# Interleave kernel: two half-width output tiles merged into one full-width tile, with one store per slab

A Trainium2 kernel in Tile, reviewed for correctness before it was run.

## The reference

~~~python
import numpy as np
def setup_inputs():
    batch, seq, dim = 32, 256, 1024
    return {
        "x": np.random.randn(batch, seq, dim).astype(np.float32),
        "y": np.random.randn(batch, seq, dim).astype(np.float32),
    }
def reference(x: np.ndarray, y: np.ndarray) -> np.ndarray:
    batch, seq, dim = x.shape
    result = np.zeros((batch, seq, dim * 2), dtype=np.float32)
    result[..., 0::2] = x
    result[..., 1::2] = y
    return result.astype(np.float32)
import numpy as _np_drawn
_drawn = setup_inputs
def setup_inputs():
    _np_drawn.random.seed(255864058)
    return _drawn()
~~~

## The kernel before

This version passed the check below.

~~~python
import concourse.bass as bass
import concourse.tile as tile
from concourse import mybir
def _interleave(nc, x, y, out):
    P = 128
    W = 8192
    H = W // 2
    total = 1
    for s in x.shape:
        total *= s
    n = total // (P * W)
    assert n * P * W == total
    def rows(ap, names, k):
        flat = ap.rearrange("b s d -> (b s d)")
        return flat[k * names : (k + 1) * names].rearrange("(p w) -> p w", p=P)
    fp32 = mybir.dt.float32
    xt = [nc.alloc_sbuf_tensor(f"xt{b}", [P, W], fp32).ap() for b in (0, 1)]
    yt = [nc.alloc_sbuf_tensor(f"yt{b}", [P, W], fp32).ap() for b in (0, 1)]
    ot = [nc.alloc_sbuf_tensor(f"ot{b}", [P, W], fp32).ap() for b in (0, 1)]
    xsem = [nc.alloc_semaphore(f"xsem{b}") for b in (0, 1)]
    hsem = nc.alloc_semaphore("hsem")
    ysem = [nc.alloc_semaphore(f"ysem{b}") for b in (0, 1)]
    woven = nc.alloc_semaphore("woven")
    osem = [nc.alloc_semaphore(f"osem{b}") for b in (0, 1)]
    xs = [rows(x, P * W, k) for k in range(n)]
    ys = [rows(y, P * W, k) for k in range(n)]
    os_ = [rows(out, 2 * P * W, k) for k in range(n)]
    nc.sync.dma_start(out=xt[0][:, :H], in_=xs[0][:, :H]).then_inc(xsem[0], 16)
    nc.sync.dma_start(out=xt[0][:, H:], in_=xs[0][:, H:]).then_inc(hsem, 16)
    for k in range(n):
        b = k % 2
        if k >= 2:
            nc.sync.wait_ge(woven, 4 * (k - 2) + 3)
        if k:
            nc.sync.dma_start(out=xt[b], in_=xs[k]).then_inc(xsem[b], 16)
        if k >= 2:
            nc.sync.wait_ge(woven, 4 * (k - 2) + 4)
        nc.sync.dma_start(out=yt[b], in_=ys[k]).then_inc(ysem[b], 16)
    for k in range(n):
        b = k % 2
        for h in (0, 1):
            c = slice(h * H, (h + 1) * H)
            if h == 0:
                nc.vector.wait_ge(xsem[b], 16 * (k // 2 + 1))
            elif k == 0:
                nc.vector.wait_ge(hsem, 16)
            if k:
                nc.vector.wait_ge(osem[h], 16 * k)
            nc.vector.tensor_copy(out=ot[h][:, 0::2], in_=xt[b][:, c]).then_inc(woven, 1)
            if h == 0:
                nc.vector.wait_ge(ysem[b], 16 * (k // 2 + 1))
            nc.vector.tensor_copy(out=ot[h][:, 1::2], in_=yt[b][:, c]).then_inc(woven, 1)
    for k in range(n):
        for h in (0, 1):
            nc.scalar.wait_ge(woven, 4 * k + 2 * h + 2)
            nc.scalar.dma_start(
                out=os_[k][:, h * W : (h + 1) * W], in_=ot[h]
            ).then_inc(osem[h], 16)
    nc.scalar.wait_ge(osem[0], 16 * n)
    used = sorted(s.num for s in [*xsem, hsem, *ysem, woven, osem[0]])
    assert used == list(range(used[0], used[-1] + 1)), used
    nc.scalar.sem_clear(range(used[0], used[-1] + 1))
    nc.sync.nop(nofuse=True).wait_op(osem[1], 16 * n, "sem-ge").then_inc(
        osem[1], -16 * n
    )
def tile_interleave_kernel(tc, x, y, out):
    nc = tc.nc
    tc.close()
    tc.compile()
    _interleave(nc, x, y, out)
    blocks = nc.main_func.blocks
    for engine in (mybir.EngineType.SP, mybir.EngineType.SP):
        opening = blocks[0].instructions
        at, moved = next(
            (b, i)
            for b in blocks[1:]
            for i in b.instructions
            if i.engine == engine and i.opcode == "DMACopy"
        )
        assert not (moved.sync_info and moved.sync_info.on_wait)
        body = at.instructions
        body.remove(moved)
        gate = next(
            n
            for n, i in enumerate(opening)
            if i.engine == engine and i.opcode == "Drain"
        )
        opening.insert(gate, moved)
        at.instructions = body
        blocks[0].instructions = opening
_INS = ['x', 'y']
_OUTS = [((32, 256, 2048), 'float32')]
def kernel(**inputs):
    import numpy as _np
    import concourse.bacc as _bacc
    import concourse.tile as _tile
    from concourse import mybir as _mybir
    from concourse.bass_utils import run_bass_kernel_spmd as _run
    nc = _bacc.Bacc("TRN2", target_bir_lowering=False, num_devices=1)
    arrays, args = {}, []
    for name in _INS:
        a = _np.ascontiguousarray(inputs[name])
        if a.dtype.kind in "iu":
            a = a.astype(_np.int64)
        arrays[f"in_{name}_dram"] = a
        args.append(nc.dram_tensor(f"in_{name}_dram", a.shape, _mybir.dt.from_np(a.dtype), kind="ExternalInput").ap())
    for i, (shape, dtype) in enumerate(_OUTS):
        dt = _mybir.dt.from_np(_np.dtype(dtype))
        args.append(nc.dram_tensor(f"out_{i}_dram", shape, dt, kind="ExternalOutput").ap())
    with _tile.TileContext(nc) as tc:
        tile_interleave_kernel(tc, *args)
    r = _run(nc, [arrays], core_ids=[0])
    got = tuple(r.results[0][f"out_{i}_dram"] for i in range(len(_OUTS)))
    return got[0]
~~~

## The change

The kernel interleaves `x` and `y` element by element along the last axis, working in eight slabs of 128 × 8192 elements per input. The change replaces the two half-width output tiles with one tile `ot` of `[P, 2 * W]`, so each slab takes two full-width strided copies on the Vector engine and one 8 MiB store. This halves the number of copies and stores. The `woven` thresholds are rescaled to two increments per slab, and the store semaphores now alternate by slab parity instead of by half.

~~~diff
--- before.py
+++ after.py
@@ -15,9 +15,9 @@
         return flat[k * names : (k + 1) * names].rearrange("(p w) -> p w", p=P)
     fp32 = mybir.dt.float32
     xt = [nc.alloc_sbuf_tensor(f"xt{b}", [P, W], fp32).ap() for b in (0, 1)]
     yt = [nc.alloc_sbuf_tensor(f"yt{b}", [P, W], fp32).ap() for b in (0, 1)]
-    ot = [nc.alloc_sbuf_tensor(f"ot{b}", [P, W], fp32).ap() for b in (0, 1)]
+    ot = nc.alloc_sbuf_tensor("ot", [P, 2 * W], fp32).ap()
     xsem = [nc.alloc_semaphore(f"xsem{b}") for b in (0, 1)]
     hsem = nc.alloc_semaphore("hsem")
     ysem = [nc.alloc_semaphore(f"ysem{b}") for b in (0, 1)]
     woven = nc.alloc_semaphore("woven")
@@ -29,41 +29,33 @@
     nc.sync.dma_start(out=xt[0][:, H:], in_=xs[0][:, H:]).then_inc(hsem, 16)
     for k in range(n):
         b = k % 2
         if k >= 2:
-            nc.sync.wait_ge(woven, 4 * (k - 2) + 3)
+            nc.sync.wait_ge(woven, 2 * (k - 2) + 1)
         if k:
             nc.sync.dma_start(out=xt[b], in_=xs[k]).then_inc(xsem[b], 16)
         if k >= 2:
-            nc.sync.wait_ge(woven, 4 * (k - 2) + 4)
+            nc.sync.wait_ge(woven, 2 * (k - 2) + 2)
         nc.sync.dma_start(out=yt[b], in_=ys[k]).then_inc(ysem[b], 16)
     for k in range(n):
         b = k % 2
-        for h in (0, 1):
-            c = slice(h * H, (h + 1) * H)
-            if h == 0:
-                nc.vector.wait_ge(xsem[b], 16 * (k // 2 + 1))
-            elif k == 0:
-                nc.vector.wait_ge(hsem, 16)
-            if k:
-                nc.vector.wait_ge(osem[h], 16 * k)
-            nc.vector.tensor_copy(out=ot[h][:, 0::2], in_=xt[b][:, c]).then_inc(woven, 1)
-            if h == 0:
-                nc.vector.wait_ge(ysem[b], 16 * (k // 2 + 1))
-            nc.vector.tensor_copy(out=ot[h][:, 1::2], in_=yt[b][:, c]).then_inc(woven, 1)
+        nc.vector.wait_ge(xsem[b], 16 * (k // 2 + 1))
+        if k == 0:
+            nc.vector.wait_ge(hsem, 16)
+        else:
+            nc.vector.wait_ge(osem[1 - b], 16 * ((k - 1) // 2 + 1))
+        nc.vector.tensor_copy(out=ot[:, 0::2], in_=xt[b]).then_inc(woven, 1)
+        nc.vector.wait_ge(ysem[b], 16 * (k // 2 + 1))
+        nc.vector.tensor_copy(out=ot[:, 1::2], in_=yt[b]).then_inc(woven, 1)
     for k in range(n):
-        for h in (0, 1):
-            nc.scalar.wait_ge(woven, 4 * k + 2 * h + 2)
-            nc.scalar.dma_start(
-                out=os_[k][:, h * W : (h + 1) * W], in_=ot[h]
-            ).then_inc(osem[h], 16)
-    nc.scalar.wait_ge(osem[0], 16 * n)
+        nc.scalar.wait_ge(woven, 2 * k + 2)
+        nc.scalar.dma_start(out=os_[k], in_=ot).then_inc(osem[k % 2], 16)
+    assert n % 2 == 0
+    nc.scalar.wait_ge(osem[0], 8 * n)
     used = sorted(s.num for s in [*xsem, hsem, *ysem, woven, osem[0]])
     assert used == list(range(used[0], used[-1] + 1)), used
     nc.scalar.sem_clear(range(used[0], used[-1] + 1))
-    nc.sync.nop(nofuse=True).wait_op(osem[1], 16 * n, "sem-ge").then_inc(
-        osem[1], -16 * n
-    )
+    nc.sync.nop(nofuse=True).wait_op(osem[1], 8 * n, "sem-ge").then_inc(osem[1], -8 * n)
 def tile_interleave_kernel(tc, x, y, out):
     nc = tc.nc
     tc.close()
     tc.compile()
~~~

## The check

The check is the build for the chip, then a run in the instruction-level simulator with its race detector on. The run must end, and the outputs must be finite and agree with the reference within bounds. The ways it can end:

A. it passes
B. a data race: two accesses to the same memory (SBUF, PSUM or DRAM) that nothing orders
C. a semaphore race: a wait that different increments can meet, or an increment or clear that is not ordered with a wait and can change what the wait sees
D. deadlock or hang: instructions wait on each other for ever, whether the build finds the cycle, the simulator stops, or the run times out
E. NaN or inf turns up in an output or on the way
F. wrong values: finite, but they differ from the reference by more than the check allows
G. a read of memory that was never written or still holds another tile's data, or an access out of bounds
H. the build refuses the kernel: no space, an operand or instruction that the hardware rules do not allow, or a check of the builder such as low-precision accumulation
I. the chip stops the program with an error

## The review, before the run

The total is 8,388,608 elements and `P * W` is 1,048,576, so `n = 8`.

**Reuse of `ot` (highest risk).** There is now one output tile, so slab k must not be woven until store k-1 has finished reading.
- The Vector engine waits `osem[1 - b] >= 16 * ((k - 1) // 2 + 1)`, and the store signals `osem[k % 2]`.
- k=1 waits `osem[0] >= 16`, which is store 0. k=2 waits `osem[1] >= 16`, store 1. k=3 waits `osem[0] >= 32`, store 2. k=7 waits `osem[0] >= 64`, store 6.
- Each threshold is exactly the total after store k-1. Parity and count are right on every trip.
- Stores are fully serialised by this chain, so two stores are never in flight on one semaphore and partial DMA increments cannot satisfy a wait early.

**Store after weave.** Scalar waits `woven >= 2 * k + 2`. The x copy of slab k brings `woven` to 2k+1 and the y copy to 2k+2, so both are complete before the store is issued.

**Reloads of `xt` and `yt`.** Sync waits `2 * (k - 2) + 1` before refilling `xt[b]`, and `2 * (k - 2) + 2` before refilling `yt[b]`. These are the completions of the x and y copies of slab k-2, the last readers. The earlier load into the same buffer was already awaited through `xsem` (and `hsem` for slab 0) or `ysem` before that copy, so write-after-write is ordered too.

**First slab.** `xt[0]` arrives in two halves on `xsem[0]` and `hsem`. The full-width copy at k=0 waits for both. From k=2 on, the whole tile arrives on `xsem[0]`, reaching 32 as expected.

**Two copies into one tile.** The even and odd columns are disjoint. The earlier version already issued such a pair back to back with nothing between them at `h == 1`. Here a `ysem` wait separates them.

**Deadlock.** The loads for slabs 0 and 1 need no wait. Copies 0 release loads 2 and store 0, and store 0 releases copies 1. The chain repeats without a cycle. It loses overlap between weave and store, which costs time only.

**Ending.**
- `osem[0]` receives stores 0, 2, 4 and 6, so 64 = `8 * n`. `osem[1]` receives stores 1, 3, 5 and 7, also 64. `assert n % 2 == 0` holds.
- Before `sem_clear`, Scalar has seen `woven >= 16`. That follows the Vector engine's last waits on `xsem`, `ysem` and `osem[0]`.
- Sync's last `woven` wait (12) precedes the slab-7 y load, which precedes the last copy. Every wait on a cleared semaphore is therefore ordered before the clear, and all increments have landed.
- Sync's nop subtracts 64 from `osem[1]` after store 7. The Vector engine's last wait there is 48 at k=6, long before.
- The contiguity assertion sees the same seven semaphores in the same allocation order.

**Hoisted loads.** The first two SP DMAs are still the unwaited halves of `xt[0]`, so the block surgery is unaffected.

**Space and shapes.** `xt` and `yt` take 128 KiB per partition and `ot` takes 64 KiB, 192 KiB in all and unchanged. That fits the roughly 208 KiB given by the Trainium skill's SBUF page. Copies are 8192 elements into 8192 positions at step 2, with the last index 16383 in range.

**Layout and numerics.** Input index `P*W*k + p*W + w` maps to output `2*P*W*k + 2*W*p + 2*w`, which is `ot[p, 2w]` in slab k. The odd positions match in the same way. These are fp32 copies with no arithmetic, and every column is written before each store.

**Least trusted place.** The store row is now exactly 64 KiB per partition, where it was 32 KiB. The Trainium skill's DMA page puts the trouble at rows longer than 64 KiB with no fitting divisor. 16384 elements divide freely, so even a split gives few descriptors.

A 92%, B 2%, C 2%, D 1%, E 0.3%, F 0.7%, G 0.5%, H 1%, I 0.5%.

Forecast: A

## The result

The version passed the check.

## An earlier try

An earlier version of this change failed with a semaphore race:

~~~text
SemaphoreRace: SP (I-171) decrements semaphore 106:osem from 128 to 0 and is not ordered after Activation (I-170)'s wait for it >= 112, which this update can make false again: on hardware the wait may pass before that, after it, or never.
~~~

From that version to this one:

~~~diff
--- before.py
+++ after.py
@@ -21,7 +21,7 @@
     hsem = nc.alloc_semaphore("hsem")
     ysem = [nc.alloc_semaphore(f"ysem{b}") for b in (0, 1)]
     woven = nc.alloc_semaphore("woven")
-    osem = nc.alloc_semaphore("osem")
+    osem = [nc.alloc_semaphore(f"osem{b}") for b in (0, 1)]
     xs = [rows(x, P * W, k) for k in range(n)]
     ys = [rows(y, P * W, k) for k in range(n)]
     os_ = [rows(out, 2 * P * W, k) for k in range(n)]
@@ -42,19 +42,19 @@
         if k == 0:
             nc.vector.wait_ge(hsem, 16)
         else:
-            nc.vector.wait_ge(osem, 16 * k)
+            nc.vector.wait_ge(osem[1 - b], 16 * ((k - 1) // 2 + 1))
         nc.vector.tensor_copy(out=ot[:, 0::2], in_=xt[b]).then_inc(woven, 1)
         nc.vector.wait_ge(ysem[b], 16 * (k // 2 + 1))
         nc.vector.tensor_copy(out=ot[:, 1::2], in_=yt[b]).then_inc(woven, 1)
     for k in range(n):
         nc.scalar.wait_ge(woven, 2 * k + 2)
-        nc.scalar.dma_start(out=os_[k], in_=ot).then_inc(osem, 16)
-    nc.scalar.wait_ge(woven, 2 * n)
-    nc.scalar.wait_ge(osem, 16 * (n - 1))
-    used = sorted(s.num for s in [*xsem, hsem, *ysem, woven])
+        nc.scalar.dma_start(out=os_[k], in_=ot).then_inc(osem[k % 2], 16)
+    assert n % 2 == 0
+    nc.scalar.wait_ge(osem[0], 8 * n)
+    used = sorted(s.num for s in [*xsem, hsem, *ysem, woven, osem[0]])
     assert used == list(range(used[0], used[-1] + 1)), used
     nc.scalar.sem_clear(range(used[0], used[-1] + 1))
-    nc.sync.nop(nofuse=True).wait_op(osem, 16 * n, "sem-ge").then_inc(osem, -16 * n)
+    nc.sync.nop(nofuse=True).wait_op(osem[1], 8 * n, "sem-ge").then_inc(osem[1], -8 * n)
 def tile_interleave_kernel(tc, x, y, out):
     nc = tc.nc
     tc.close()
~~~

## Which parts matter

Each of these was run through the same check:

- the change without its part at lines 33 to 33 (from `nc.sync.wait_ge(woven, 4 * (k - 2) + 3)`) of the kernel before: deadlocked ("DeadlockException: Deadlock detected! / simulate(): machine quiescent with 3 timeline(s) still parked — deadlock: /   core 0 I-128: parked on SemWait { wait: SyncWait { sync_type: semaphore, id: 101, ant_name: Some("xsem1"), wait_mode: sem_ge_imm, wait_value: Some(32), wait_reg: None }, receive_overhead_ns: 11 }")
- the change without its part at lines 41 to 59 (from `for h in (0, 1):`) of the kernel before: was refused by the build ("IndexError: too many indices for AP: access pattern is 1-dimensional, but 2 were indexed /   line 109, in kernel: tile_interleave_kernel(tc, *args) /   line 68, in tile_interleave_kernel: _interleave(nc, x, y, out)")
- the change without its part at lines 63 to 65 (from `nc.sync.nop(nofuse=True).wait_op(osem[1], 16 * n, "sem-ge").then_inc(`) of the kernel before: deadlocked ("DeadlockException: Deadlock detected! / simulate(): machine quiescent with 1 timeline(s) still parked — deadlock: /   core 0 I-170: parked on SemWait { wait: SyncWait { sync_type: semaphore, id: 107, ant_name: Some("osem1"), wait_mode: sem_ge_imm, wait_value: Some(128), wait_reg: None }, receive_overhead_ns: 0 }")

## Why

**`ot` is one buffer, and each reuse waits for the store before it.** With `n = 8`, slab k may overwrite `ot` only after store k-1 has read it. The line is `nc.vector.wait_ge(osem[1 - b], 16 * ((k - 1) // 2 + 1))`, and the store signals `osem[k % 2]`. The waits at k = 1, 3, 5, 7 are 16, 32, 48, 64 on `osem[0]`. Those at k = 2, 4, 6 are 16, 32, 48 on `osem[1]`. Each equals the running total just after store k-1. Writing `osem[b]` would make slab 1 wait for store 1, which itself waits for slab 1, and so hang (not run).

**Stores never overlap on a semaphore.** Store k waits for `woven` to reach `2 * k + 2`, so it follows the copies of slab k, which follow the end of store k-1. Partial increments of two stores cannot mix.

**The rescaled `woven` thresholds.** There are now two increments per slab. With the x refill left at `4 * (k - 2) + 3`, that run deadlocked. At k = 3 the old formula asks for 7, which only the x copy of slab 3 can produce. That copy needs the very load being held back, and the tool shows a wait on `xsem1` for 32, the Vector engine's wait for that slab. The new value at k = 3 is 3, the x copy of slab 1 and the last reader of `xt[1]`.

**The tail.** This is where the earlier try failed. It had one `osem`. Scalar waited for 112 on it, and Sync's nop waited for 128 and then subtracted 128. The value 112 was sure to be reached, since `woven` reaches 16 only after the Vector engine has itself seen 112. Nothing, however, made Scalar execute its wait before the subtraction. The last store could finish and Sync could take the count to 0 first, which is what the message reports.

In this version Scalar and Sync each reset a different store semaphore:
- Scalar waits on `osem[0]` for `8 * n` = 64, the sum of stores 0, 2, 4 and 6, and clears it later in its own stream.
- Sync alone waits for 64 on `osem[1]` at the end and subtracts 64. Scalar has no wait on `osem[1]`.
- The Vector engine's last wait on `osem[1]` is 48 at k = 6. It precedes the copies of slab 7, which bring `woven` to 16, which releases store 7, which supplies the final 16 that the nop needs.
- The Vector engine's last wait on `osem[0]`, at k = 7, precedes the same copies. Scalar passes `woven` 16 before its clear.

The final count matters as well. With the old nop left in, the run deadlocked on `osem1` waiting for 128, because only four stores signal it and they sum to 64.

**The store loop and copies change together.** Keeping lines 41 to 59, which hold the old copy loop, the old store loop and Scalar's old final wait, was refused by the build, since `ot[h]` on a single tile is a one-dimensional access pattern.

**What is not settled.** No run shows whether one `osem` would pass if only Scalar's wait on it were removed. The race report names that wait alone. No run removes the `hsem` wait, the `osem` wait in the copy loop or the rescaled y threshold by itself.

## On a chip

The pass does not show how the chip splits the store's rows of exactly 64 KiB per partition: the Trainium skill's DMA page describes trouble for rows longer than that, in some shapes, and gives no measurement at this size. Nothing shown says how the version runs or how fast it is on a chip.

## The review in hindsight

The forecast was right. Two steps decided it. The first was working the thresholds of the `ot` reuse through in numbers ("k=7 waits `osem[0] >= 64`, store 6"). The second was treating the ending as a question of order as well as of value: "Every wait on a cleared semaphore is therefore ordered before the clear". The earlier try failed on exactly that second question.

There is one real flaw. On why the Vector engine's last wait on `osem[1]` comes before the subtraction, the review says only that it is "48 at k=6, long before". Distance in time is not an order. The chain is that wait, then the slab 7 copies, then `woven` at 16, then store 7, then the nop. The review also never states that Scalar has no wait on `osem[1]`, which is the point on which the earlier try and this version differ. Its least trusted place was the store row length, whereas the earlier try and one of the three partial runs failed at the semaphore tail.

## What to carry to other kernels

When a semaphore is cleared or decremented at the end, list every engine that waits on it and find the chain that puts each wait before that update; a value sure to be reached is not enough if the wait may execute after the reset. Giving each resetting engine a semaphore on which all other waits are already ordered is one arrangement that passed here. When a change alters the number of increments per trip, recompute every threshold and final total, because a single old formula left behind deadlocked two of the runs.
